# HGRN2 decay-level pipeline on the vector engine: how the first factors of each iteration are signalled through h_factors

A Trainium2 kernel in raw Bass, reviewed for correctness before it was run.

## The reference

~~~python
import math
import jax, jax.numpy as jnp
from jax import lax
import numpy as np
D_MODEL = 1024
BATCH = 1
SEQ = 256
DEPTH = 2
CHUNK = 64
N_MIXERS = 2
NORM_EPS = 1e-6
ATTN_HEADS = 16
ATTN_KV_HEADS = 4
ATTN_HEAD_DIM = 64
ATTN_GROUP = ATTN_HEADS // ATTN_KV_HEADS
ATTN_WINDOW = 128
WINDOW_CHUNKS = ATTN_WINDOW // CHUNK
ROPE_THETA = 10000.0
ATTN_IN_DIM = (ATTN_HEADS + 2 * ATTN_KV_HEADS) * ATTN_HEAD_DIM
HGRN_HEADS = 8
HGRN_KEY_DIM = D_MODEL // HGRN_HEADS
HGRN_VAL_DIM = D_MODEL // HGRN_HEADS
HGRN_IN_DIM = 4 * D_MODEL
PEER_HEADS = 8
PEER_N_KEYS = 128
PEER_N_EXPERTS = PEER_N_KEYS * PEER_N_KEYS
PEER_TOPK = 16
PEER_QUERY_DIM = 256
PEER_HALF = PEER_QUERY_DIM // 2
PEER_BLOCK = 128
N_ATTN_LAYERS = (DEPTH + N_MIXERS - 1) // N_MIXERS
N_HGRN_LAYERS = DEPTH // N_MIXERS
kernel_name = "hybrid_swa_hgrn2_peer_trunk"
def rmsnorm(x, gain):
    xf = x.astype(jnp.float32)
    y = xf * lax.rsqrt(jnp.mean(xf * xf, axis=-1, keepdims=True) + NORM_EPS)
    return (y * gain.astype(jnp.float32)).astype(x.dtype)
def rope_tables(seq):
    pos = jnp.arange(seq, dtype=jnp.float32)
    inv_freq = ROPE_THETA ** (-jnp.arange(0, ATTN_HEAD_DIM, 2, dtype=jnp.float32) / ATTN_HEAD_DIM)
    ang = pos[:, None] * inv_freq[None, :]
    return jnp.cos(ang)[None, :, None, :], jnp.sin(ang)[None, :, None, :]
def apply_rope(t, cos, sin):
    t1, t2 = jnp.split(t, 2, axis=-1)
    return jnp.concatenate([t1 * cos - t2 * sin, t2 * cos + t1 * sin], axis=-1)
def swa_attention(xn, w_in, sinks, w_out):
    B, S, _ = xn.shape
    nC = S // CHUNK
    qkv = xn @ w_in
    q, k, v = jnp.split(qkv, [ATTN_HEADS * ATTN_HEAD_DIM, (ATTN_HEADS + ATTN_KV_HEADS) * ATTN_HEAD_DIM], axis=-1)
    cos, sin = rope_tables(S)
    q = apply_rope(q.reshape(B, S, ATTN_HEADS, ATTN_HEAD_DIM).astype(jnp.float32), cos, sin)
    k = apply_rope(k.reshape(B, S, ATTN_KV_HEADS, ATTN_HEAD_DIM).astype(jnp.float32), cos, sin)
    v = v.reshape(B, S, ATTN_KV_HEADS, ATTN_HEAD_DIM).astype(jnp.float32)
    qc = q.reshape(B, nC, CHUNK, ATTN_KV_HEADS, ATTN_GROUP, ATTN_HEAD_DIM)
    kc = k.reshape(B, nC, CHUNK, ATTN_KV_HEADS, ATTN_HEAD_DIM)
    vc = v.reshape(B, nC, CHUNK, ATTN_KV_HEADS, ATTN_HEAD_DIM)
    def shift(t, j):
        return jnp.pad(t, ((0, 0), (j, 0), (0, 0), (0, 0), (0, 0)))[:, :nC]
    offsets = list(range(WINDOW_CHUNKS - 1, -1, -1))
    k_band = jnp.concatenate([shift(kc, j) for j in offsets], axis=2)
    v_band = jnp.concatenate([shift(vc, j) for j in offsets], axis=2)
    chunk_idx = jnp.arange(nC)[:, None]
    valid = jnp.concatenate([jnp.broadcast_to(chunk_idx >= j, (nC, CHUNK)) for j in offsets], axis=1)
    scores = jnp.einsum('bcqkgd,bcskd->bckgqs', qc, k_band) * (ATTN_HEAD_DIM ** -0.5)
    scores = jnp.where(valid[None, :, None, None, None, :], scores, -jnp.inf)
    sink = sinks.astype(jnp.float32).reshape(1, 1, ATTN_KV_HEADS, ATTN_GROUP, 1, 1)
    m = jnp.maximum(jnp.max(scores, axis=-1, keepdims=True), sink)
    p = jnp.exp(scores - m)
    probs = p / (jnp.sum(p, axis=-1, keepdims=True) + jnp.exp(sink - m))
    out = jnp.einsum('bckgqs,bcskd->bcqkgd', probs, v_band).reshape(B, S, ATTN_HEADS * ATTN_HEAD_DIM)
    return out.astype(xn.dtype) @ w_out
def hgrn2(xn, w_in, lower_bound, out_gain, w_out):
    B, S, _ = xn.shape
    nC = S // CHUNK
    q, f, i, g = jnp.split(xn @ w_in, 4, axis=-1)
    q = jax.nn.silu(q.astype(jnp.float32))
    gate = lower_bound + (1.0 - lower_bound) * jax.nn.sigmoid(f.astype(jnp.float32))
    log_f = jnp.log(gate)
    k = 1.0 - gate
    iv = i.astype(jnp.float32)
    def to_chunks(t, d):
        return t.reshape(B, nC, CHUNK, HGRN_HEADS, d).transpose(1, 0, 3, 2, 4)
    qs = to_chunks(q, HGRN_KEY_DIM)
    ks = to_chunks(k, HGRN_KEY_DIM)
    vs = to_chunks(iv, HGRN_VAL_DIM)
    bs = jnp.cumsum(to_chunks(log_f, HGRN_KEY_DIM), axis=-2)
    causal = jnp.tril(jnp.ones((CHUNK, CHUNK), dtype=bool))
    def step(state, inp):
        qc, kc, vc, bc = inp
        diff = bc[:, :, :, None, :] - bc[:, :, None, :, :]
        decay = jnp.exp(jnp.where(causal[:, :, None], diff, -jnp.inf))
        scores = jnp.einsum('bhtd,bhsd,bhtsd->bhts', qc, kc, decay)
        o = jnp.einsum('bhts,bhse->bhte', scores, vc) + jnp.einsum('bhtd,bhde->bhte', qc * jnp.exp(bc), state)
        b_last = bc[:, :, -1:, :]
        state = jnp.exp(b_last)[:, :, 0, :, None] * state + jnp.einsum('bhsd,bhse->bhde', kc * jnp.exp(b_last - bc), vc)
        return state, o
    state0 = jnp.zeros((B, HGRN_HEADS, HGRN_KEY_DIM, HGRN_VAL_DIM), jnp.float32)
    _, o = lax.scan(step, state0, (qs, ks, vs, bs))
    o = o.transpose(1, 0, 3, 2, 4).reshape(B, S, HGRN_HEADS, HGRN_VAL_DIM)
    o = rmsnorm(o, out_gain) * jax.nn.silu(g.astype(jnp.float32)).reshape(B, S, HGRN_HEADS, HGRN_VAL_DIM)
    return o.reshape(B, S, D_MODEL).astype(xn.dtype) @ w_out
def peer_ffn(xn, w_q, sub_keys, u_tab, v_tab):
    B, S, D = xn.shape
    xb_all = xn.reshape(-1, PEER_BLOCK, D)
    keys_f = sub_keys.astype(jnp.float32)
    def block(xb):
        q = (xb @ w_q).reshape(PEER_BLOCK, PEER_HEADS, 2, PEER_HALF).astype(jnp.float32)
        s = jnp.einsum('phcd,hckd->phck', q, keys_f)
        sv, si = lax.top_k(s, PEER_TOPK)
        cand = sv[:, :, 0, :, None] + sv[:, :, 1, None, :]
        cv, ci = lax.top_k(cand.reshape(PEER_BLOCK, PEER_HEADS, PEER_TOPK * PEER_TOPK), PEER_TOPK)
        i1 = jnp.take_along_axis(si[:, :, 0], ci // PEER_TOPK, axis=-1)
        i2 = jnp.take_along_axis(si[:, :, 1], ci % PEER_TOPK, axis=-1)
        expert = i1 * PEER_N_KEYS + i2
        gates = jax.nn.softmax(cv, axis=-1)
        u = u_tab[expert]
        act = jax.nn.gelu(jnp.einsum('pd,phkd->phk', xb, u).astype(jnp.float32), approximate=False)
        return jnp.einsum('phk,phkd->pd', (gates * act).astype(xb.dtype), v_tab[expert])
    return lax.map(block, xb_all).reshape(B, S, D)
def setup_inputs(seed: int = 0) -> dict:
    key = jax.random.key(seed)
    ks = jax.random.split(key, 16)
    f32 = jnp.float32
    nrm = lambda k, shape, scale: jax.random.normal(k, shape, f32) * scale
    return {
        'x': nrm(ks[0], (BATCH, SEQ, D_MODEL), 1.0),
        'mixer_norm': 1.0 + nrm(ks[1], (DEPTH, D_MODEL), 0.01),
        'attn_w_in': nrm(ks[2], (N_ATTN_LAYERS, D_MODEL, ATTN_IN_DIM), D_MODEL ** -0.5),
        'attn_sinks': nrm(ks[3], (N_ATTN_LAYERS, ATTN_HEADS), 0.5),
        'attn_w_out': nrm(ks[4], (N_ATTN_LAYERS, ATTN_HEADS * ATTN_HEAD_DIM, D_MODEL), (ATTN_HEADS * ATTN_HEAD_DIM) ** -0.5),
        'hgrn_w_in': nrm(ks[5], (N_HGRN_LAYERS, D_MODEL, HGRN_IN_DIM), D_MODEL ** -0.5),
        'hgrn_lb_raw': nrm(ks[6], (N_HGRN_LAYERS, HGRN_HEADS * HGRN_KEY_DIM), 0.5),
        'hgrn_out_norm': 1.0 + nrm(ks[7], (N_HGRN_LAYERS, HGRN_VAL_DIM), 0.01),
        'hgrn_w_out': nrm(ks[8], (N_HGRN_LAYERS, D_MODEL, D_MODEL), D_MODEL ** -0.5),
        'ffn_norm': 1.0 + nrm(ks[9], (DEPTH, D_MODEL), 0.01),
        'peer_w_q': nrm(ks[10], (DEPTH, D_MODEL, PEER_HEADS * PEER_QUERY_DIM), D_MODEL ** -0.5),
        'peer_sub_keys': nrm(ks[11], (DEPTH, PEER_HEADS, 2, PEER_N_KEYS, PEER_HALF), PEER_HALF ** -0.5),
        'peer_u': nrm(ks[12], (DEPTH, PEER_N_EXPERTS, D_MODEL), D_MODEL ** -0.5),
        'peer_v': nrm(ks[13], (DEPTH, PEER_N_EXPERTS, D_MODEL), D_MODEL ** -0.5),
        'final_norm': 1.0 + nrm(ks[14], (D_MODEL,), 0.01),
    }
def reference(x, mixer_norm, attn_w_in, attn_sinks, attn_w_out, hgrn_w_in, hgrn_lb_raw, hgrn_out_norm,
              hgrn_w_out, ffn_norm, peer_w_q, peer_sub_keys, peer_u, peer_v, final_norm):
    lb = jnp.cumsum(jax.nn.softmax(hgrn_lb_raw.astype(jnp.float32), axis=0), axis=0)
    lb = lb - lb[0]
    h = x
    for i in range(DEPTH):
        xn = rmsnorm(h, mixer_norm[i])
        j = i // N_MIXERS
        if i % N_MIXERS == 0:
            h = h + swa_attention(xn, attn_w_in[j], attn_sinks[j], attn_w_out[j])
        else:
            h = h + hgrn2(xn, hgrn_w_in[j], lb[j], hgrn_out_norm[j], hgrn_w_out[j])
        h = h + peer_ffn(rmsnorm(h, ffn_norm[i]), peer_w_q[i], peer_sub_keys[i], peer_u[i], peer_v[i])
    return rmsnorm(h, final_norm)
_drawn_inputs = setup_inputs
def setup_inputs(seed=0):
    import zlib
    import numpy as np
    out = dict(_drawn_inputs(seed))
    spreads = {}
    factors = {'mixer_norm': 6.552,
     'attn_sinks': 8.0,
     'hgrn_out_norm': 42.442,
     'ffn_norm': 25.16,
     'peer_sub_keys': 2.669,
     'peer_u': 2.932,
     'final_norm': 33.047}
    for name, (base, spread) in spreads.items():
        noise = np.random.default_rng([zlib.crc32(name.encode()), seed]).standard_normal(out[name].shape)
        drawn = base * np.exp(spread * noise) if base else spread * noise
        out[name] = __import__('jax').numpy.asarray(drawn.astype(out[name].dtype))
    for name, factor in factors.items():
        out[name] = (out[name] * factor).astype(out[name].dtype)
    return out
~~~

## The kernel before

This version failed with a semaphore race:

~~~text
SemaphoreRace: PE (I-10707) waits for semaphore $169 h_factors >= 1, which can be met by DVE (I-7313) (incremented it to 1) and also by DVE (I-7314) (incremented it to 2): on hardware the wait may pass after either.
~~~

Parts that the change does not touch are left out, as marked.

~~~python
from contextlib import ExitStack
import numpy as np
import concourse.bass as bass
from concourse import mybir
F32 = mybir.dt.float32
U32 = mybir.dt.uint32
ALU = mybir.AluOpType
ACT = mybir.ActivationFunctionType
AX = mybir.AxisListType.X
P = 128
TILES = 2
D = 1024
KT = D // P
EPS = 1e-6
HALF = 512
ITERS = 4
GQ, HD = 4, 64
QK = (GQ + 1) * HD
AW = (GQ + 2) * HD
AIN = KT * AW
CHUNK = 64
BLOCKED = -3e38
HH = 2
LEVELS = 7
HIN = KT * HALF
PH, KEYS, TOPK = 8, 128, 16
EXPERTS = KEYS * KEYS
RH = 2
RHC = RH * 2
RING = 8
DIAGS = 4
PER = PH * TOPK
PHASES = 4
LOWEST = -3.4e38
HEAD = 8
ATTN_PERIOD = 20
HGRN_PERIOD = 17
MIXED = 96
UNITS = 5
ROUTE_PE = (103, 105, 0, 16, 40)
ROUTE_SCORE = (106, 108, 9, 25, 49)
ROUTE_EXP = (111, 118, 17, 52, 74)
PAIR_DVE = {2: tuple(range(10, 21)),
            3: tuple(range(34, 40)) + tuple(range(51, 56)),
            4: (56,) + tuple(range(68, 74)) + tuple(range(85, 89))}
HEAD_DVE = {0: tuple(range(107, 114)), 1: tuple(range(114, 121))}
class InOrder:
# ... lines 48 to 52 left out
    def __call__(self, instruction):
        self.n += 1
        instruction.then_inc(self.done, 1)
        self.engine.wait_ge(self.done, self.n)
def bands(ap, n):
    return ap.rearrange("p (n w) -> p n w", n=n)
def levels_before(tile, i):
    per = LEVELS + 1
    return i * per if tile == 0 else ITERS * per + i * (per + 1)
def trunk(nc, x, cos, sin, masks_attn, masks_hgrn, ident_in, iota_in, gains, sinks, lb_raw, out_gain,
          attn_in, attn_out, hgrn_in, hgrn_out, route_w, experts, out):
    with ExitStack() as ctx:
        def sb(name, shape, dtype=F32):
            return ctx.enter_context(nc.sbuf_tensor(name, shape, dtype))
        def ps(name, shape):
            return ctx.enter_context(nc.psum_tensor(name, shape, F32))
        def sem(name):
            return ctx.enter_context(nc.semaphore(name))
# ... lines 71 to 117 left out
        MIX = 7400
# ... lines 119 to 125 left out
        rot_s = part(QK)
        rqk = bands(part(2 * (QK + HD)), 2)
        qkT = bands(part(2 * 3 * P), 2)
        vA = bands(part(ITERS * HD), ITERS)
        v_cur = part(HD)
        kA = bands(part(ITERS * P), ITERS)
        sm = part(2 * HALF)
        prob = part(GQ * 2 * P)
        pT = part(GQ * 2 * P)
        a_on = bands(part(2 * GQ * HD), 2)
        a_oT = bands(part(2 * GQ * HD), 2)
        mx, mxs, nm, sink_d, sink_e, den, den_s, rden = (bands(part(2 * GQ), 2) for _ in range(8))
        at[0] = 0
        sg = part(2 * HALF)
        hkq = part(4 * P)
        hk, hq = hkq[:, 0:2 * P], hkq[:, 2 * P:4 * P]
        sufpre = part(4 * P)
        suf, pre = sufpre[:, 0:2 * P], sufpre[:, 2 * P:4 * P]
        kq = bands(part(2 * 4 * P), 2)
        hv = part(2 * P)
        gg = part(2 * P)
# ... lines 147 to 150 left out
        KA = bands(part(ITERS * 2 * P), ITERS)
        VA = bands(part(ITERS * 2 * P), ITERS)
# ... lines 153 to 158 left out
        rbank = ps("rbank", [P, HALF])
        ab = ps("ab", [P, 2, HALF])
        cbank = ps("cbank", [P, HALF])
        x0_in, x1_in, ident_sem = sem("x0_in"), sem("x1_in"), sem("ident_sem")
# ... lines 163 to 185 left out
        h_proj, h_act, h_gs, h_odd = sem("h_proj"), sem("h_act"), sem("h_gs"), sem("h_odd")
        h_factors, h_score, h_scT = sem("h_factors"), sem("h_score"), sem("h_scT")
        h_o, h_sq, h_ims, h_rstd = sem("h_o"), sem("h_sq"), sem("h_ims"), sem("h_rstd")
        h_on_ready, h_oT_ps, h_oT_ready = sem("h_on_ready"), sem("h_oT_ps"), sem("h_oT_ready")
# ... lines 190 to 192 left out
        EARLY = ((cos_t[:], cos), (sin_t[:], sin), (amask[:], masks_attn),
                 (sink_t[:], sinks.to_broadcast([P, 4 * GQ])), (lbr[:], lb_raw))
        LATE = ((iota16[:], iota_in.to_broadcast([P, TOPK])), (hmask[:], masks_hgrn),
# ... lines 196 to 212 left out
        def banks0(g):
            return (ab[:, 0], ab[:, 1], cbank[:]) if g % 2 == 0 else (acc[:, 0:HALF], acc[:, HALF:D], rbank[:])
        def scored(u):
            return slice(0, 2) if u % UNITS == 0 else slice(2, 4) if u % UNITS == 1 else slice(0, 4)
# ... lines 217 to 339 left out
        def _(act):
# ... lines 341 to 348 left out
            def norm_xT(k, side):
                act.wait_ge(xT_ps, 2 * k + 1)
                copy(xTs[:, side, 0:4], ab[:, 0].rearrange("p (k t) -> p k t", k=4)).then_inc(xT_act, 1)
            def exps(n, w, source, to):
                g2 = n % 2
# ... lines 354 to 364 left out
            def exp0(g):
                side = sm[:, g % 2 * HALF:(g % 2 + 1) * HALF]
                exps(g, P, lambda c: bands(side, GQ)[:, c], lambda c: bands(side, GQ)[:, c])
            def pT0(g):
                act.wait_ge(a_pT_ps, g + 1)
# ... lines 370 to 373 left out
            def attention(i, r):
                n = ITERS + i
                if r == 8:
                    act.wait_ge(a_proj, n + 1)
                    copy(v_cur, ab[:, 0, QK:AW]).then_inc(a_v, 1)
                elif r == 11:
                    act.wait_ge(a_qkT_ps, n + 1)
                    copy(qkT[:, n % 2], ab[:, 1, 0:3 * P]).then_inc(a_qkT, 1)
                elif r == 15:
                    w = 192
                    if i == 0:
                        act.wait_ge(cleared, 1)
                    exps(n, w, lambda g: bands(sm[:, 0:GQ * w], GQ)[:, g], lambda g: bands(prob, GQ)[:, g, 2 * P - w:2 * P])
                elif r == 17:
                    act.wait_ge(a_pT_ps, ITERS + 2 * i + 1)
                    copy(pT[:, 0:HALF], ab[:, 1]).then_inc(a_pT_act, 1)
                elif r == 22:
                    act.wait_ge(a_oT_ps, n + 1)
                    copy(a_oT[:, n % 2], cbank[:, 256:512]).then_inc(a_oT_ready, 1)
            def hgrn(tile, i, r):
                n = tile * ITERS + i
                if r == 14:
                    act.wait_ge(h_proj, 2 * n + 2)
                    values = VA[:, i] if tile == 0 else hv
                    copy(bands(values, 2), ab[:, :, 256:384])
                    link(act.activation(bands(sg, 2), ab[:], ACT.Sigmoid))
                    for j in range(HH):
                        last = act.activation(pre[:, j * P:(j + 1) * P], sg[:, j * HALF + P:j * HALF + 2 * P], ACT.Identity,
                                              scale=one_lb[:, i * 2 + j:i * 2 + j + 1], bias=lb[:, i * 2 + j:i * 2 + j + 1])
                    last.then_inc(h_act, 1)
# ... lines 404 to 415 left out
            def route_copy(p, unit):
                u = unit_phase(p, unit) * UNITS + unit
                act.wait_ge(r_proj, u + 1)
                cols = scored(u)
                copy(rqT[:, cols], bands(rbank_of(u)[:], RHC)[:, cols]).then_inc(r_qT, 1)
            def route_exp(p, unit):
                u = unit_phase(p, unit) * UNITS + unit
                act.wait_ge(g_shift, u + 1)
                hs = heads_of(u)
                act.activation(ge[:, hs], cvs[:, hs], ACT.Exp).then_inc(g_exp, 1)
            def foreground(n):
                tile, q = own_tile(n // PER), n % PER
                k = n % TOPK
                act.wait_ge(dots_ready, n + 1)
                link(act.activation(gel[:, k:k + 1], dots[:, k:k + 1], ACT.Gelu))
                if k == 0:
                    act.wait_ge(r_gate, n // TOPK + 1)
                link(copy(coef[:, k:k + 1], gate[:, tile, q:q + 1], scale=gel[:, k:k + 1]))
                if n >= DIAGS:
                    act.wait_ge(slots_free, n - DIAGS + 1)
                copy(diag[:, n % DIAGS], ident[:], scale=coef[:, k:k + 1]).then_inc(diag_ready, 1)
            def beside(p, q):
                tile = 1 - own_tile(p)
                if q == 2:
                    if p:
                        act.wait_ge(h_ready, evacuations(p))
                    else:
                        act.wait_ge(x1_in, 16)
                    norm_squares(norm_at(p, 0), tile)
                elif q == 3:
                    norm_sqrt(norm_at(p, 0))
                elif q == 6 and p < 3:
                    norm_xT(norm_at(p, 0), 0)
                for unit in range(2, UNITS):
                    if q == ROUTE_PE[unit] + 8:
                        route_copy(p, unit)
                    elif q == ROUTE_EXP[unit]:
                        route_exp(p, unit)
                if p == 3:
                    return
                for i in range(ITERS):
                    if p == 0:
                        attention(i, q - HEAD - ATTN_PERIOD * i)
                    else:
                        hgrn(tile, i, q - HEAD - HGRN_PERIOD * i)
                if q == MIXED + 1:
                    act.wait_ge(h_ready, evacuations(p) + 1)
                    norm_squares(norm_at(p, 1), tile)
                elif q == MIXED + 2:
                    norm_sqrt(norm_at(p, 1))
                elif q == MIXED + 5:
                    norm_xT(norm_at(p, 1), 1)
                for unit in range(2):
                    if q == ROUTE_PE[unit] + 2:
                        route_copy(p, unit)
                    elif q == ROUTE_EXP[unit]:
                        route_exp(p, unit)
            act.dma_start(ident[:], ident_in).then_inc(ident_sem, 16)
            for to, of in EARLY:
                act.dma_start(to, of).then_inc(early_in, 16)
            act.wait_ge(x0_in, 16)
            norm_squares(0, 0)
            norm_sqrt(0)
            act.wait_ge(lb_zero, 1)
            act.activation(lbe[:], lbp[:], ACT.Exp).then_inc(lb_exp, 1)
            norm_xT(0, 0)
            v0(0)
            qk0(0)
            v0(1)
            exp0(0)
            qk0(1)
            pT0(0)
            v0(2)
            exp0(1)
            oT0(0)
            qk0(2)
            pT0(1)
            v0(3)
            exp0(2)
            oT0(1)
            qk0(3)
            pT0(2)
            exp0(3)
            oT0(2)
            pT0(3)
            oT0(3)
            act.wait_ge(h_ready, 1)
            norm_squares(1, 0)
            norm_sqrt(1)
            norm_xT(1, 1)
            for unit in range(2):
                route_copy(-1, unit)
            for unit in range(2):
                route_exp(-1, unit)
            for p in range(PHASES):
                link.restart()
                for q in range(PER):
                    foreground(p * PER + q)
                    beside(p, q)
            act.wait_ge(h_ready, evacuations(PHASES))
            norm_squares(norm_at(3, 1), 1)
            norm_sqrt(norm_at(3, 1))
        @block.vector
        def _(dve):
            link = InOrder(dve, dve_done)
            def norm_ims(k):
                dve.wait_ge(ss_ready, k + 1)
                link(dve.tensor_scalar(ms[:], ss[:], 1.0 / D, EPS, ALU.mult, ALU.add))
                dve.reciprocal(ims[:], ms[:]).then_inc(ims_ready, 1)
            def norm_scale(k, tile, slot, loads):
                dve.wait_ge(gain_in[slot], 16 * loads)
                dve.wait_ge(rstd_ready, k + 1)
                dve.scalar_tensor_tensor(xn[:, tile], h[:, tile], rstd[:], gain[:, slot], ALU.mult, ALU.mult).then_inc(norm_done, 1)
            def norm_xT(k, side):
                dve.wait_ge(xT_ps, 2 * k + 2)
                dve.tensor_copy(xTs[:, side, 4:8], ab[:, 1].rearrange("p (k t) -> p k t", k=4)).then_inc(xT_dve, 1)
            def add_up(tile, bank):
                dve.tensor_tensor(h[:, tile], h[:, tile], bank, ALU.add).then_inc(h_ready, 1)
            def rotate(n, tile, bank):
                dve.wait_ge(a_v, n + 1)
                qk = bands(bank[:, 0:QK], GQ + 1)
                heads = [P, GQ + 1, HD // 2]
                c, sn = cos_t[:, tile].unsqueeze(1), sin_t[:, tile].unsqueeze(1)
                dve.tensor_tensor(bands(rot_c, GQ + 1), qk, c.broadcast_to([P, GQ + 1, HD]), ALU.mult)
                dve.tensor_tensor(bands(rot_s, GQ + 1)[:, :, 0:32], qk[:, :, 32:64], sn[:, :, 0:32].broadcast_to(heads), ALU.mult)
                link(dve.tensor_tensor(bands(rot_s, GQ + 1)[:, :, 32:64], qk[:, :, 0:32], sn[:, :, 32:64].broadcast_to(heads), ALU.mult))
            def rotated(n):
                to = rqk[:, n % 2]
                dve.tensor_tensor(to[:, 0:QK], rot_c, rot_s, ALU.add)
                dve.tensor_tensor(to[:, QK:QK + HD], rot_c[:, QK - HD:QK], rot_s[:, QK - HD:QK], ALU.add).then_inc(a_rope, 1)
            def shifts(n, i, source):
                g2 = n % 2
                sink = sink_t[:, i * GQ:(i + 1) * GQ]
                link(dve.reduce_max(mx[:, g2], source, AX))
                link(dve.tensor_tensor(mxs[:, g2], mx[:, g2], sink, ALU.max))
                dve.tensor_tensor(sink_d[:, g2], sink, mxs[:, g2], ALU.subtract)
                dve.tensor_scalar(nm[:, g2], mxs[:, g2], -1.0, None, ALU.mult).then_inc(a_nm, 1)
            def denominators(n):
                g2 = n % 2
                dve.wait_ge(a_exp, n + 1)
                link(dve.tensor_tensor(den_s[:, g2], den[:, g2], sink_e[:, g2], ALU.add))
                link(dve.reciprocal(rden[:, g2], den_s[:, g2]))
            def weigh(n, bank):
                dve.wait_ge(a_o, n + 1)
                dve.tensor_tensor(bands(a_on[:, n % 2], GQ), bands(bank[:, 0:GQ * HD], GQ),
                                  rden[:, n % 2].unsqueeze(2).broadcast_to([P, GQ, HD]), ALU.mult).then_inc(a_on_ready, 1)
            def rope0(g):
                rotate(g, 0, banks0(g)[0])
                rotated(g)
            def mask0(g):
                dve.wait_ge(a_score, g + 1)
                side = bands(sm[:, g % 2 * HALF:(g % 2 + 1) * HALF], GQ)
                for half in range(2):
                    last = dve.scalar_tensor_tensor(side[:, half:GQ:2], bands(banks0(g)[2 - half][:, 0:2 * P], 2), HD ** -0.5,
                                                    amask[:, 0:128].unsqueeze(1).broadcast_to([P, 2, P]), ALU.mult, ALU.add)
                link(last)
                shifts(g, g, side)
            def attention(i, r):
                n = ITERS + i
                w = 192
                if r == 8:
                    rotate(n, 1, ab[:, 0])
                elif r == 9:
                    rotated(n)
                elif r == 13:
                    dve.wait_ge(a_score, n + 1)
                    for half, bank in ((0, ab[:, 1]), (1, cbank[:])):
                        last = dve.scalar_tensor_tensor(
                            bands(sm[:, 0:GQ * w], GQ)[:, half:GQ:2], bands(bank[:, 0:2 * w], 2),
                            HD ** -0.5, amask[:, 128:320].unsqueeze(1).broadcast_to([P, 2, w]), ALU.mult, ALU.add)
                    link(last)
                elif r == 14:
                    shifts(n, i, bands(sm[:, 0:GQ * w], GQ))
                elif r == 16:
                    denominators(n)
                elif r == 18:
                    dve.wait_ge(a_pT_ps, ITERS + 2 * i + 2)
                    dve.tensor_copy(pT[:, HALF:D], cbank[:]).then_inc(a_pT_dve, 1)
                elif r == 20:
                    weigh(n, cbank[:])
            def produce(level):
                to = kq[:, level % 2]
                if level == 1:
                    dve.tensor_tensor(to[:, 2 * P:4 * P], hq, pre, ALU.mult).then_inc(h_factors, 1)
                else:
                    dve.tensor_tensor(to, hkq, sufpre, ALU.mult).then_inc(h_factors, 1)
            def extend(level):
                b = 1 << (level - 1)
                blocks = 2 * P // (2 * b)
                pv = pre.rearrange("p (n two b) -> p n two b", two=2, b=b)
                sv_ = suf.rearrange("p (n two b) -> p n two b", two=2, b=b)
                link(dve.tensor_tensor(sv_[:, :, 0], sv_[:, :, 0], pv[:, :, 1, b - 1:b].broadcast_to([P, blocks, b]), ALU.mult))
                link(dve.tensor_tensor(pv[:, :, 1], pv[:, :, 1], pv[:, :, 0, b - 1:b].broadcast_to([P, blocks, b]), ALU.mult))
            def consume(tile, i, level):
                dve.wait_ge(h_score, levels_before(tile, i) + level + 1)
                side = (cbank[:], ab[:, 1])[level % 2][:, 0:256]
                if level > LEVELS:
                    return dve.tensor_copy(scX, side)
                return dve.copy_predicated(bands(scT, 2), hmask[:, level].unsqueeze(1).broadcast_to([P, 2, P]), bands(side, 2))
            def hgrn(tile, i, r):
                n = tile * ITERS + i
                if r == 15:
                    dve.wait_ge(h_act, n + 1)
                    dve.memset(suf, 1.0)
                    dve.tensor_scalar(hk, pre, -1.0, 1.0, ALU.mult, ALU.add)
                    link(dve.tensor_tensor(bands(hq, 2), ab[:, :, 0:P], bands(sg, 2)[:, :, 0:P], ALU.mult))
                    produce(1)
                    dve.sem_inc(h_factors, 1)
                    extend(1)
                elif r == 16:
                    dve.tensor_tensor(bands(gg, 2), ab[:, :, 384:512], bands(sg, 2)[:, :, 384:512], ALU.mult).then_inc(h_gs, 1)
                elif 17 <= r <= 22:
                    level = r - 15
                    link(consume(tile, i, level - 2))
                    produce(level)
                    extend(level)
                elif r == 23:
                    link(consume(tile, i, 6))
                    if tile == 0:
                        dve.tensor_tensor(KA[:, i], hk, suf, ALU.mult)
                    else:
                        dve.tensor_tensor(kq[:, 0, 2 * P:4 * P], hq, pre, ALU.mult).then_inc(h_factors, 1)
                elif r == 24:
                    consume(tile, i, 7).then_inc(h_odd, 1)
                    dve.wait_ge(h_gs, n + 1)
                    dve.tensor_tensor(bands(gg, 2), bands(gg, 2), ogain[:].unsqueeze(1).broadcast_to([P, 2, P]), ALU.mult)
                elif r == 25 and tile == 1:
                    consume(tile, i, 8).then_inc(h_scT, 1)
                elif r == 28:
                    dve.wait_ge(h_sq, n + 1)
                    link(dve.tensor_scalar(hms, hss, 1.0 / P, EPS, ALU.mult, ALU.add))
                    dve.reciprocal(him, hms).then_inc(h_ims, 1)
                elif r == 30:
                    dve.wait_ge(h_rstd, n + 1)
                    link(dve.tensor_tensor(bands(h_on, 2), bands(cbank[:, 256:512], 2), hrs.unsqueeze(2).broadcast_to([P, 2, P]), ALU.mult))
                    dve.tensor_tensor(h_on, h_on, gg, ALU.mult).then_inc(h_on_ready, 1)
            def top(u, c):
                if c == scored(u).start:
                    dve.wait_ge(r_score, u + 1)
                source = rbank_of(u)[:, c * KEYS:(c + 1) * KEYS]
                link(dve.max(sv[:, c, 0:8], source))
                dve.max_index(si[:, c, 0:8], sv[:, c, 0:8], source)
                link(dve.match_replace(rest[:, c], sv[:, c, 0:8], source, LOWEST))
                link(dve.max(sv[:, c, 8:16], rest[:, c]))
                last = dve.max_index(si[:, c, 8:16], sv[:, c, 8:16], rest[:, c])
                if c == scored(u).stop - 1:
                    last.then_inc(r_top, 1)
                else:
                    link(last)
            def candidates(u):
                hs, cs = heads_of(u), scored(u)
                count = hs.stop - hs.start
                dve.wait_ge(r_top, u + 1)
                dve.tensor_copy(sif[:, cs], si[:, cs])
                by_half = sv[:, cs].rearrange("p (h c) k -> p h c k", c=2)
                grid = [P, count, TOPK, TOPK]
                link(dve.tensor_tensor(cand[:, hs].rearrange("p h (a b) -> p h a b", b=TOPK),
                                       by_half[:, :, 0].unsqueeze(3).broadcast_to(grid),
                                       by_half[:, :, 1].unsqueeze(2).broadcast_to(grid), ALU.add))
                for r in range(hs.start, hs.stop):
                    last = dve.max(cvt[:, r, 0:8], cand[:, r])
                link(last)
            def first_eight(u):
                hs = heads_of(u)
                for r in range(hs.start, hs.stop):
                    dve.max_index(ci[:, r, 0:8], cvt[:, r, 0:8], cand[:, r])
                    last = dve.match_replace(crest[:, r], cvt[:, r, 0:8], cand[:, r], LOWEST)
                link(last)
            def second_eight(u):
                hs = heads_of(u)
                for r in range(hs.start, hs.stop):
                    last = dve.max(cvt[:, r, 8:16], crest[:, r])
                link(last)
                dve.tensor_tensor(cvs[:, hs], cvt[:, hs], cvt[:, hs, 0:1].broadcast_to([P, hs.stop - hs.start, TOPK]),
                                  ALU.subtract).then_inc(g_shift, 1)
                for r in range(hs.start, hs.stop):
                    last = dve.max_index(ci[:, r, 8:16], cvt[:, r, 8:16], crest[:, r])
                link(last)
            def grid_of(u):
                cs = scored(u)
                return picks[:, cs].rearrange("p c (k a) -> p (c k) a", a=TOPK), [P, (cs.stop - cs.start) * TOPK, TOPK]
            def compare(u):
                hs = heads_of(u)
                dve.tensor_scalar(cab[:, hs, 0], ci[:, hs], 4, None, ALU.logical_shift_right)
                link(dve.tensor_scalar(cab[:, hs, 1], ci[:, hs], TOPK - 1, None, ALU.bitwise_and))
                link(dve.tensor_copy(cabf[:, hs], cab[:, hs]))
                to, shape = grid_of(u)
                link(dve.tensor_tensor(to, cabf[:, hs].rearrange("p h c k -> p (h c k)").unsqueeze(2).broadcast_to(shape),
                                       iota16[:].unsqueeze(1).broadcast_to(shape), ALU.is_equal))
            def pick(u):
                cs = scored(u)
                to = picks[:, cs].rearrange("p c (k a) -> p c k a", a=TOPK)
                link(dve.tensor_tensor(to, to, sif[:, cs].unsqueeze(2).broadcast_to([P, cs.stop - cs.start, TOPK, TOPK]), ALU.mult))
            def choose(u):
                hs = heads_of(u)
                p, count = u // UNITS, hs.stop - hs.start
                to, _ = grid_of(u)
                link(dve.reduce_sum(chosen[:, hs].rearrange("p h c k -> p (h c k)"), to, AX))
                link(dve.scalar_tensor_tensor(expert[:, hs], chosen[:, hs, 0], float(KEYS), chosen[:, hs, 1], ALU.mult, ALU.add))
                here = slice(first_head(u) * TOPK, (first_head(u) + count) * TOPK)
                dve.tensor_scalar(idx[:, own_tile(p), here], expert[:, hs].rearrange("p h k -> p (h k)"), float((p // 2) * EXPERTS), None,
                                  ALU.add).then_inc(r_done, count)
            def gates(u):
                hs = heads_of(u)
                p, count = u // UNITS, hs.stop - hs.start
                dve.wait_ge(g_exp, u + 1)
                link(dve.reduce_sum(gsum[:, hs], ge[:, hs], AX))
                link(dve.reciprocal(ginv[:, hs], gsum[:, hs]))
                here = slice(first_head(u) * TOPK, (first_head(u) + count) * TOPK)
                dve.tensor_tensor(gate[:, own_tile(p), here].rearrange("p (h k) -> p h k", k=TOPK), ge[:, hs],
                                  ginv[:, hs].unsqueeze(2).broadcast_to([P, count, TOPK]), ALU.mult).then_inc(r_gate, count)
            def route_pair(u, t):
                if t < 4:
                    top(u, t)
                elif t == 4:
                    candidates(u)
                elif t == 5:
                    first_eight(u)
                elif t == 6:
                    second_eight(u)
                elif t == 7:
                    compare(u)
                elif t == 8:
                    pick(u)
                elif t == 9:
                    choose(u)
                else:
                    gates(u)
            def route_head(u, t):
                if t < 2:
                    top(u, scored(u).start + t)
                elif t == 2:
                    candidates(u)
                elif t == 3:
                    first_eight(u)
                    second_eight(u)
                elif t == 4:
                    compare(u)
                    pick(u)
                elif t == 5:
                    choose(u)
                else:
                    gates(u)
            def foreground(n):
                tile, k = own_tile(n // PER), n % RING
                dve.wait_ge(slot_in[k], 16 * (n // RING + 1))
                dve.tensor_tensor_reduce(out=u_rows(k), in0=u_rows(k), in1=xn[:, tile], scale=1.0, scalar=0.0,
                                         op0=ALU.mult, op1=ALU.add, accum_out=dots[:, n % TOPK:n % TOPK + 1]).then_inc(dots_ready, 1)
            def beside(p, q):
                tile = 1 - own_tile(p)
                if q == 1 and p:
                    dve.wait_ge(slots_free, p * PER)
                    add_up(tile, acc[:])
                elif q == 3:
                    norm_ims(norm_at(p, 0))
                elif q == 4:
                    norm_scale(norm_at(p, 0), tile, 0, (1, 2, 2, 3)[p])
                elif q == 7 and p < 3:
                    norm_xT(norm_at(p, 0), 0)
                for unit in range(2, UNITS):
                    if q in PAIR_DVE[unit]:
                        route_pair(p * UNITS + unit, PAIR_DVE[unit].index(q))
                if p == 3:
                    return
                for i in range(ITERS):
                    if p == 0:
                        attention(i, q - HEAD - ATTN_PERIOD * i)
                    else:
                        hgrn(tile, i, q - HEAD - HGRN_PERIOD * i)
                if q == MIXED:
                    if p == 0:
                        dve.wait_ge(a_outproj, 2 * ITERS)
                    else:
                        dve.wait_ge(h_outproj, p * ITERS)
                    add_up(tile, y[:])
                    if p == 0:
                        link(dve.memset(scT, 0.0))
                elif q == MIXED + 2:
                    norm_ims(norm_at(p, 1))
                elif q == MIXED + 3:
                    norm_scale(norm_at(p, 1), tile, 1, (1, 2, 2)[p])
                elif q == MIXED + 6:
                    norm_xT(norm_at(p, 1), 1)
                for unit in range(2):
                    if q in HEAD_DVE[unit]:
                        route_head((p + 1) * UNITS + unit, HEAD_DVE[unit].index(q))
            norm_ims(0)
            norm_scale(0, 0, 0, 1)
            dve.wait_ge(early_in, 16 * len(EARLY))
            dve.tensor_tensor(lbp[:], lbr[:], lbr[:], ALU.subtract).then_inc(lb_zero, 1)
            norm_xT(0, 0)
            dve.wait_ge(lb_exp, 1)
            link(dve.reciprocal(lbp[:], lbe[:]))
            link(dve.tensor_tensor(lbe[:], lbe[:], lbp[:], ALU.mult))
            link(dve.tensor_tensor(lb[:], lbe[:], lbe[:], ALU.subtract))
            dve.tensor_scalar(one_lb[:], lb[:], -1.0, 1.0, ALU.mult, ALU.add).then_inc(lb_ready, 1)
            rope0(0)
            mask0(0)
            rope0(1)
            denominators(0)
            mask0(1)
            weigh(0, banks0(0)[2])
            rope0(2)
            denominators(1)
            mask0(2)
            weigh(1, banks0(1)[2])
            rope0(3)
            denominators(2)
# ... lines 824 to 849 left out
        def _(pe):
            def transposes(k, tile, half):
                if half == 0:
                    pe.wait_ge(norm_done, k + 1)
                for c in range(4):
                    at_ = (half * 4 + c) * P
                    last = nc.tensor.transpose(ab[:, half, c * P:(c + 1) * P], xn[:, tile, at_:at_ + P], ident[:])
                last.then_inc(xT_ps, 1)
            def project_qkv(to, w, ks):
# ... lines 859 to 916 left out
            def attention(i, r):
                n = ITERS + i
                w = 192
                if 0 <= r < KT:
                    if r == 0:
                        pe.wait_ge(wattn_in[i % 2], 16 * (i // 2 + 1))
                        if i > 0:
                            pe.wait_ge(a_v, n)
                            pe.wait_ge(a_rope, n)
                    project_qkv(ab[:, 0], wmix[:, i % 2, 0:AIN], range(r, r + 1))
                elif r == 10:
                    if i == 0:
                        pe.wait_ge(xT_dve, norm_at(0, 0) + 1)
                    transpose_qk(n, ab[:, 1])
                elif r == 12:
                    pe.wait_ge(a_qkT, n + 1)
                    for g in range(GQ):
                        bank = (ab[:, 1], cbank)[g % 2]
                        rows = slice(g % 2 * HD, g % 2 * HD + HD)
                        q = qkT[rows, n % 2, g // 2 * P:(g // 2 + 1) * P]
# ... lines 937 to 940 left out
                elif r in (16, 17):
                    pe.wait_ge(a_exp, n + 1)
                    bank = (ab[:, 1], cbank)[r - 16]
                    for g in range(2 * (r - 16), 2 * (r - 16) + 2):
                        for b in range(2):
# ... lines 946 to 963 left out
            def project(n, j, s):
# ... lines 965 to 971 left out
                if s < 4:
                    c = s // 2
                    for k in range(s % 2 * 4, s % 2 * 4 + 4):
                        nc.tensor.matmul(ab[:, j, c * P:(c + 1) * P], w[:, k, c * P:(c + 1) * P], xTs[:, 0, k], start=k == 0, stop=k == KT - 1)
                else:
                    ks = (range(0, 3), range(3, 6), range(6, 8))[s - 4]
                    for k in ks:
                        last = nc.tensor.matmul(ab[:, j, 256:512], xTs[:, 0, k], w[:, k, 256:512], start=k == 0, stop=k == KT - 1)
                    if s == 6:
                        last.then_inc(h_proj, 1)
            def scores(tile, i, level):
                pe.wait_ge(h_factors, levels_before(tile, i) + level + 1)
                if level == 1:
                    pe.wait_ge(h_gs, tile * ITERS + i + 1)
                for j in range(HH):
                    own = slice(j * P, (j + 1) * P)
                    keys = hk[:, own] if level < 2 else KA[:, i, own] if level > LEVELS else kq[:, level % 2, own]
                    queries = hq[:, own] if level == 0 else kq[:, level % 2, 2 * P + j * P:2 * P + (j + 1) * P]
                    last = nc.tensor.matmul((cbank[:], ab[:, 1])[level % 2][:, own], keys, queries, start=True, stop=True)
                last.then_inc(h_score, 1)
            def hgrn(tile, i, r):
# ... lines 993 to 1184 left out
_ORDER = ["x", "cos", "sin", "masks_attn", "masks_hgrn", "ident_in", "iota_in", "gains", "sinks", "lb_raw", "out_gain",
          "attn_in", "attn_out", "hgrn_in", "hgrn_out", "route_w", "experts"]
def kernel(**inputs):
# ... lines 1188 to 1192 left out
    args = [nc.dram_tensor(n, arrays[n].shape, mybir.dt.from_np(arrays[n].dtype), kind="ExternalInput").ap() for n in _ORDER]
    args.append(nc.dram_tensor("out", (TILES, P, D), F32, kind="ExternalOutput").ap())
# ... lines 1195 to 1198 left out
~~~

## The change

Each HGRN iteration builds decayed key and query factors level by level on the vector engine, and the tensor engine turns each level into a score matrix. The change makes the instruction that writes `hq` announce level 0 itself. The vector engine then waits on that same count before level 1 is produced, which replaces both the in-order link and the separate sequencer increment. Every step of `h_factors` is meant to belong to one completed instruction, in a fixed order.

~~~diff
--- before.py
+++ after.py
@@ -617,11 +617,11 @@
                 if r == 15:
                     dve.wait_ge(h_act, n + 1)
                     dve.memset(suf, 1.0)
                     dve.tensor_scalar(hk, pre, -1.0, 1.0, ALU.mult, ALU.add)
-                    link(dve.tensor_tensor(bands(hq, 2), ab[:, :, 0:P], bands(sg, 2)[:, :, 0:P], ALU.mult))
+                    dve.tensor_tensor(bands(hq, 2), ab[:, :, 0:P], bands(sg, 2)[:, :, 0:P], ALU.mult).then_inc(h_factors, 1)
+                    dve.wait_ge(h_factors, levels_before(tile, i) + 1)
                     produce(1)
-                    dve.sem_inc(h_factors, 1)
                     extend(1)
                 elif r == 16:
                     dve.tensor_tensor(bands(gg, 2), ab[:, :, 384:512], bands(sg, 2)[:, :, 384:512], ALU.mult).then_inc(h_gs, 1)
                 elif 17 <= r <= 22:
~~~

## The check

The check is the build for the chip, then a run in the instruction-level simulator with its race detector on. The run must end, and the outputs must be finite and agree with the reference within bounds. The ways it can end:

A. it passes
B. a data race: two accesses to the same memory (SBUF, PSUM or DRAM) that nothing orders, a PSUM bank conflict among them
C. a semaphore race: a wait that different increments can meet, or an increment or clear that is not ordered with a wait and can change what the wait sees
D. deadlock or hang: instructions wait on each other for ever, whether the build finds the cycle, the simulator stops, or the run times out
E. NaN or inf turns up in an output or on the way
F. wrong values: finite, but they differ from the reference by more than the check allows
G. a read of memory that was never written or still holds another tile's data, or an access out of bounds
H. the build refuses the kernel: no space, an operand or instruction that the hardware rules do not allow, or a check of the builder such as low-precision accumulation
I. the chip stops the program with an error

## The review, before the run

**The reported race.** Before, `produce(1)` attached an increment to a tensor instruction and `dve.sem_inc(h_factors, 1)` followed from the sequencer. The Trainium skill's PSUM page says a sequencer instruction waits only for earlier work to be dispatched, not to complete. The two increments were therefore unordered, and PE's first wait could pass on either.

Now `hq` raises the count to base+1. DVE waits for `levels_before(tile, i) + 1`, and only then can `produce(1)` raise it to base+2. The increments are ordered and all come from DVE.

**Counts.**
- Tile 0: r=15 gives 2 and r=17..22 gives 6 (levels 2 to 7), so 8. `levels_before` is 8i.
- Tile 1: one more at r=23 gives 9. `levels_before` is 32+9i, and the final value is 68.
- PE waits for base+level+1: base+1 at level 0, base+2 at level 1, base+9 at level 8.
- `h_score` rises once per `scores` call and `consume` uses the same formula.
- The new DVE wait depends only on the instruction just before it, so it cannot block on PE.

**Same-engine read after write.** The VectorE page says the pipeline drain does not make this safe without a semaphore. The removed link covered `hq` (read by `produce(1)`) and, through in-order completion, `suf` and `hk`. The wait on the `hq` increment covers the same three. `InOrder` counts only its own calls, so one fewer link leaves it consistent. `extend(1)` overwrites `pre` after `produce(1)` has read it, in DVE order.

**Level 0 on PE.** It reads `hk` and `hq` and writes `cbank[:, 0:256]`. `hk` precedes `hq` on DVE, so base+1 covers both. Concurrent DVE work writes `kq[:, 1]`, `suf` and `pre`, which level 0 does not touch.

**Buffer reuse.**
- `kq[:, 1]`: its last PE reader is level 7 of the previous iteration, closed by `consume(tile, i, 7)`.
- `kq[:, 0]`: level L-2 is consumed under a link before `produce(L)`. The tile-1 level-8 queries are written after `link(consume(tile, i, 6))`.
- `hk`, `hq`: PE reads `hq` at level 0 and `hk` at levels 0 and 1, and both levels are consumed long before the next r=15.
- `pre`, `sg`: ACT rewrites them at its next r=14, after the `h_o` and `h_ims` chain of the previous iteration.

**PSUM.**
- `ab[:, 1]`: level 1 waits for `h_gs`, so the DVE reads for `hq` and `gg` are finished. Later odd levels follow a consumed predecessor.
- `cbank`: level 2 needs `produce(2)`, which follows the linked `consume` of level 0.
- Next projection: it enters `ab[:, 1]` at r=24, and `h_odd` appears to exist for this. The wait itself is in omitted lines.

**Numerics.** `produce(1)` uses `pre` before `extend(1)`, so an odd token sees its own gate, which is correct for a block of one. Later levels double the block. `KA` holds the full suffix, and the tile-1 queries hold the full prefix. `scT` is zeroed once, and the masked positions repeat every iteration.

**Least trusted place.** It is `cbank` where two iterations meet. With a period of 17, r=31 or 32 of iteration i is r=14 or 15 of i+1. If the transposed output sits in `cbank` and ACT evacuates it there, PE's level-0 score must come after that copy. At level 0, `scores` itself waits only for `h_factors`. The order must come from ACT doing the copy before it raises `h_act`, or from PE waiting for `h_oT_ready` first. Both would be in omitted lines.

The edit leaves the `h_act` to `h_factors` chain intact, and the old `sem_inc` could fire just as early, so no new exposure appears. The earlier stop does mean that the later HGRN steps and phases 2 and 3 have less evidence behind them.

A 0.70, B 0.09, C 0.07, D 0.04, E 0.01, F 0.05, G 0.02, H 0.01, I 0.01

Forecast: A

## The result

The version failed with a data race.

~~~text
RaceCondition: Single-core race (core 0)
WRITE(mix) without proper synchronization with prior op READ(mix) which is DVE instruction #754, but this WRITE is only synchronized with DVE instructions through #753.
Prior Instruction I-7326 : DVE TensorTensor wait:S[dve_done]>=32 out=[dt.float32@mix_set+2048:[[7400, 128], [1, 512]]] in=[dt.float32@mix_set+1024:[[7400, 128], [1, 512]], dt.float32@mix_set+1536:[[7400, 128], [1, 512]]] op=AluOpType.mult  update:S[h_factors]++1
Current Instruction I-7327 : DVE TensorTensor out=[dt.float32@mix_set+1536:[[7400, 128], [4, 64], [1, 2]]] in=[dt.float32@mix_set+1536:[[7400, 128], [4, 64], [1, 2]], dt.float32@mix_set+1795:[[7400, 128], [4, 64], [0, 2]]] op=AluOpType.mult  update:S[dve_done]++1
~~~

## The repair

A later version passed the same check. Against the failing version:

~~~diff
--- before.py
+++ after.py
@@ -506,19 +506,19 @@
             for unit in range(2):
                 route_copy(-1, unit)
             for unit in range(2):
                 route_exp(-1, unit)
             for p in range(PHASES):
                 link.restart()
                 for q in range(PER):
                     foreground(p * PER + q)
                     beside(p, q)
-            act.wait_ge(h_ready, evacuations(PHASES))
+            act.wait_ge(h_ready, evacuations(PHASES) - 1)
             norm_squares(norm_at(3, 1), 1)
             norm_sqrt(norm_at(3, 1))
         @block.vector
         def _(dve):
             link = InOrder(dve, dve_done)
             def norm_ims(k):
                 dve.wait_ge(ss_ready, k + 1)
                 link(dve.tensor_scalar(ms[:], ss[:], 1.0 / D, EPS, ALU.mult, ALU.add))
                 dve.reciprocal(ims[:], ms[:]).then_inc(ims_ready, 1)
@@ -593,19 +593,20 @@
                     dve.tensor_copy(pT[:, HALF:D], cbank[:]).then_inc(a_pT_dve, 1)
                 elif r == 20:
                     weigh(n, cbank[:])
             def produce(level):
                 to = kq[:, level % 2]
                 if level == 1:
                     dve.tensor_tensor(to[:, 2 * P:4 * P], hq, pre, ALU.mult).then_inc(h_factors, 1)
                 else:
                     dve.tensor_tensor(to, hkq, sufpre, ALU.mult).then_inc(h_factors, 1)
-            def extend(level):
+            def extend(tile, i, level):
+                dve.wait_ge(h_factors, levels_before(tile, i) + level + 1)
                 b = 1 << (level - 1)
                 blocks = 2 * P // (2 * b)
                 pv = pre.rearrange("p (n two b) -> p n two b", two=2, b=b)
                 sv_ = suf.rearrange("p (n two b) -> p n two b", two=2, b=b)
                 link(dve.tensor_tensor(sv_[:, :, 0], sv_[:, :, 0], pv[:, :, 1, b - 1:b].broadcast_to([P, blocks, b]), ALU.mult))
                 link(dve.tensor_tensor(pv[:, :, 1], pv[:, :, 1], pv[:, :, 0, b - 1:b].broadcast_to([P, blocks, b]), ALU.mult))
             def consume(tile, i, level):
                 dve.wait_ge(h_score, levels_before(tile, i) + level + 1)
                 side = (cbank[:], ab[:, 1])[level % 2][:, 0:256]
@@ -615,26 +616,26 @@
             def hgrn(tile, i, r):
                 n = tile * ITERS + i
                 if r == 15:
                     dve.wait_ge(h_act, n + 1)
                     dve.memset(suf, 1.0)
                     dve.tensor_scalar(hk, pre, -1.0, 1.0, ALU.mult, ALU.add)
                     dve.tensor_tensor(bands(hq, 2), ab[:, :, 0:P], bands(sg, 2)[:, :, 0:P], ALU.mult).then_inc(h_factors, 1)
                     dve.wait_ge(h_factors, levels_before(tile, i) + 1)
                     produce(1)
-                    extend(1)
+                    extend(tile, i, 1)
                 elif r == 16:
                     dve.tensor_tensor(bands(gg, 2), ab[:, :, 384:512], bands(sg, 2)[:, :, 384:512], ALU.mult).then_inc(h_gs, 1)
                 elif 17 <= r <= 22:
                     level = r - 15
                     link(consume(tile, i, level - 2))
                     produce(level)
-                    extend(level)
+                    extend(tile, i, level)
                 elif r == 23:
                     link(consume(tile, i, 6))
                     if tile == 0:
                         dve.tensor_tensor(KA[:, i], hk, suf, ALU.mult)
                     else:
                         dve.tensor_tensor(kq[:, 0, 2 * P:4 * P], hq, pre, ALU.mult).then_inc(h_factors, 1)
                 elif r == 24:
                     consume(tile, i, 7).then_inc(h_odd, 1)
                     dve.wait_ge(h_gs, n + 1)
~~~

## Which parts matter

Each of these was run through the same check:

- only the part of the repair at lines 515 to 515 (from `act.wait_ge(h_ready, evacuations(PHASES))`) of the failing version: failed with a data race, as before
- the repair without its part at lines 515 to 515 (from `act.wait_ge(h_ready, evacuations(PHASES))`) of the failing version: deadlocked ("DeadlockException: Deadlock detected! / simulate(): machine quiescent with 11 timeline(s) still parked — deadlock: /   core 0 I-12913: parked on DeviceAcquire { device: Engine { engine: Activation, component: WAIT_STAGE }, role: OTHER, parts: DeviceParts { mask: 65535, mode: 0 } }")

## Why

**The instructions in the message.** In the `mix` layout, `sg` takes 1024 columns, so `hkq` starts at 1024, `sufpre` at 1536 and `kq` at 2048. The prior instruction I-7326 reads 512 columns at 1024 and 512 at 1536, writes 2048, and increments `h_factors`. That is the even-level form of `produce`, `dve.tensor_tensor(to, hkq, sufpre, ALU.mult).then_inc(h_factors, 1)`.

The current instruction I-7327 writes 1536 with the pattern `[4, 64], [1, 2]`. A block step of 4 is `2 * b`, so `b` is 2 and the level is 2. Its second input starts at 1795, which is `pre` at 1792, plus `b`, plus `b - 1`. It is therefore the first line of `extend(2)`, which writes `sv_[:, :, 0]`, a part of `suf`.

**The fault.** At `17 <= r <= 22` the order is `link(consume(...))`, `produce(level)`, `extend(level)`. The wait of the link stands on I-7326 as `S[dve_done]>=32`. It covers work up to `consume`, which fits "only synchronized with DVE instructions through #753".

`produce(2)` is #754 and reads all of `suf`. The next instruction overwrites part of `suf`, and no wait on `h_factors` or `dve_done` lies between them. It is a write after a read on one engine, ordered only by program order, which the checker does not accept.

Level 1 escapes. `produce(1)` reads only `hq` and `pre`, while the first line of `extend(1)` writes `suf`. `pre` is first written by the second line, which comes after the link on the first line. By the time that link is met, `produce(1)` is done too.

The edit did not create this fault. `produce` and `extend` for levels 2 to 7 are the same before and after it. The earlier version stopped on the first `h_factors` wait of PE and hid it. The new message shows that the run now gets past that stop.

**What cures it.** `extend(tile, i, level)` now begins with `dve.wait_ge(h_factors, levels_before(tile, i) + level + 1)`. With base equal to `levels_before(tile, i)`, the `hq` instruction raises the count to base+1, `produce(1)` to base+2 and `produce(2)` to base+3. The wait therefore asks for exactly the increment of the `produce` just before it.

The next increment comes later in DVE order, so the wait can be met in only one way. This is a true ordering of the read before the write. The two call sites only pass `tile` and `i`.

**The other part.** `act.wait_ge(h_ready, evacuations(PHASES) - 1)` has nothing to do with the race, since alone it failed with the race as before. Without it the race was gone and the run deadlocked with Activation parked. It cures a second, hidden fault.

The changed line is the `h_ready` wait of ACT after the phase loop. The increments come from `add_up` on DVE. In phases 1 and 2, ACT waits for `evacuations(p)` after the add at `q == 1`, and for one more after the add at `MIXED`. The printed waits thus fit a step of two per phase.

In phase 3, `if p == 3: return` on DVE skips the `MIXED` add, so a count of two per phase asks for one add too many. The definition of `evacuations` and the DVE tail are left out, so this arithmetic is an inference. The parked message does not name the semaphore.

## On a chip

Harm on a chip is not shown: the Trainium skill's VectorE page measures stale data for a same-engine read after a write with no semaphore, but gives no measurement for a write that follows a read. If the write to `suf` did overtake the read by `produce`, the key factors in `kq` would be silently wrong.

## The review in hindsight

The step that went wrong is "`extend(1)` overwrites `pre` after `produce(1)` has read it, in DVE order." It took program order on DVE as enough for a write after a read, although the review had just refused program order for a read after a write. The result holds for level 1, but because a link stands between the two lines of `extend`, not because of DVE order.

The review then never repeated the check for levels 2 to 7. There `produce` reads `sufpre` whole, and the first line of `extend` writes `sv_[:, :, 0]` with no wait between. The lines `produce(level)` and `extend(level)`, side by side without a `link`, show it. The buffer-reuse list covered `kq`, `hk`, `hq`, `pre` and `sg`, and left out `suf`.

The counts of `h_factors` were right, and so was the finding that the semaphore race was gone. The remark that later HGRN steps "have less evidence behind them" was also right, but it was not followed to r=17, the next step that calls `produce` and `extend`. `h_ready` was not counted at all, though its printed waits and adds hint at the second fault.

## What to carry to other kernels

When a fix removes the first stop of a checker, review the code just past that stop as if it were new, because the stopped run gives no evidence about what it did not reach. For two neighbouring instructions on one engine, look for a wait not only when the second reads what the first wrote, but also when the second overwrites what the first reads. Check every value of a loop's level, since the first trip may touch other operands than the rest. Count final waits against a last trip that returns early.
